# A change to a kernel

A Trainium2 kernel in raw Bass. Each change is traced through the code before it is run; then its result is given, and at the end why.

## The inputs

From the reference program:

~~~python
D_MODEL = 1024
BATCH = 1
SEQ = 1024
DEPTH = 1
DEC_BATCH = 8
DEC_SEQ = 4
PAST_LEN = 8192
PAGE_SIZE = 128
D_MIX = D_MODEL
D_CONV = D_MIX // 2
D_LRU = D_MIX - D_CONV
CONV_GROUPS = 8
LRU_HEADS = 8
LRU_HEAD_DIM = D_LRU // LRU_HEADS
CONV_WIDTH = 31
LRU_CONV_WIDTH = 4
LRU_C = 8.0
D_FF = 2816
D_PLE = 256
D_IN = 2 * D_CONV + 2 * D_LRU
EPS = 1e-6
FFN_RES_WEIGHT = 0.5
kernel_name = "hymba_conformer_rglru_macaron_step"
~~~

The reference program's inputs, by name, type and shape:

~~~text
x_prompt: float32 [1, 1024, 1024]
x_sample: float32 [8, 4, 1024]
cache_conv: float32 [1, 8, 30, 512]
state_lru_conv: float32 [1, 8, 3, 512]
state_lru_h: float32 [1, 8, 512]
p_prompt: float32 [1, 1, 1024, 256]
p_sample: float32 [1, 8, 4, 256]
ffn1_pre_g: float32 [1, 1024]
ffn1_post_g: float32 [1, 1024]
ffn1_w_gu: float32 [1, 1024, 5632]
ffn1_w_down: float32 [1, 2816, 1024]
mix_pre_g: float32 [1, 1024]
mix_post_g: float32 [1, 1024]
w_in: float32 [1, 1024, 2048]
conv_w: float32 [1, 31, 512]
conv_b: float32 [1, 512]
conv_norm_g: float32 [1, 512]
lru_conv_w: float32 [1, 4, 512]
lru_conv_b: float32 [1, 512]
lru_wa: float32 [1, 8, 64, 64]
lru_ba: float32 [1, 512]
lru_wx: float32 [1, 8, 64, 64]
lru_bx: float32 [1, 512]
lru_lambda: float32 [1, 512]
w_out: float32 [1, 1024, 1024]
ffn2_pre_g: float32 [1, 1024]
ffn2_post_g: float32 [1, 1024]
ffn2_w_gu: float32 [1, 1024, 5632]
ffn2_w_down: float32 [1, 2816, 1024]
ple_norm_g: float32 [1, 1024]
ple_w_gate: float32 [1, 1024, 1024]
ple_w_proj: float32 [1, 256, 1024]
ple_post_g: float32 [1, 1024]
~~~

## The kernel

This version passes the check below. Parts that the changes do not touch are left out, as marked.

~~~python
from contextlib import ExitStack
import concourse.bass as bass
from concourse import mybir
F32 = mybir.dt.float32
F32R = mybir.dt.float32r
ALU = mybir.AluOpType
ACT = mybir.ActivationFunctionType
P = 128
D = 1024
KT = D // P
FF = 2816
NJ = 4
# ... lines 13 to 20 left out
CH, LH = CW - 1, LW - 1
# ... lines 22 to 30 left out
G = 2
NI = FF // P // G
WIDE = 256
HALF = KT * WIDE // 2
# ... lines 35 to 38 left out
VECTORS = [("ffn1_pre_g", 8), ("ffn1_post_g", 8), ("mix_pre_g", 8), ("mix_post_g", 8),
# ... lines 40 to 45 left out
NROWS = sum(n for _, n in VECTORS)
# ... lines 47 to 50 left out
def ring_plan():
# ... lines 52 to 63 left out
    put("params")
# ... lines 65 to 126 left out
TILES = [t for _, _, t in NORMS]
# ... lines 128 to 130 left out
def square_order():
    out = []
    for i, t in enumerate(TILES):
# ... lines 134 to 136 left out
        elif i != SEAM_POST:
# ... lines 138 to 182 left out
RING, RING_N = ring_plan()
# ... lines 184 to 186 left out
def gate_at(f, i, c):
    if isinstance(i, int) and i == 0 and c == NC - 1:
        return RING["ffn", f] + (4 + KT) * c
    return RING["ffn", f] + 4 * c
def down_at(f, i, c):
    if isinstance(i, int) and i == 0 and f == 1 and c < NC - 1:
# ... lines 193 to 196 left out
def gate_tile(f, i, c, t):
    if isinstance(i, int) and (f, i) == (0, 0):
        return RING["first", c, t]
    if isinstance(i, int) and (f, i, c) == (1, 0, 2):
        return RING["ffn", f] + 4 * 2 + KT + EARLY + t
    if isinstance(i, int) and i == NI - 1:
        return RING["ffn", f] + ((0, 1, 2, 3), (4, 13, 14, 15), (16, 25, 26, 27))[c][t]
    return gate_at(f, i, c) + t
def down_tile(f, i, c, m):
    if isinstance(i, int) and (f, i, c) == (1, 0, 1) and m >= EARLY:
        return RING["ffn", f] + 4 * 3 + KT + m
    if isinstance(i, int) and i == NI - 1:
# ... lines 209 to 212 left out
def build(nc, a, out):
    ctx = ExitStack()
    with ctx:
# ... lines 216 to 234 left out
        w_hi = [tile(f"w_hi{s}", [P, KT * WIDE], F32R) for s in range(2)]
        wl_at = [at[0], at[0] + 4 * KT * WIDE]
        w_lo = [tile(f"w_lo{s}", [P, KT * WIDE], F32R) for s in range(2)]
        raw = tile("raw", [P, KT * WIDE])
# ... lines 239 to 243 left out
        ident_r = tile("ident", [P, P], F32R)
        ident = ident_r[:, :].bitcast(F32)
        ones = tile("ones", [P, 2])
        params = tile("params", [P, 3 * P])
# ... lines 248 to 257 left out
        rawd, rawd_at, _ = place("rawd", [P, G * D])
# ... lines 259 to 265 left out
        rows = place("rows", [P, 3 * P], offset=wd_at)[0]
# ... lines 267 to 318 left out
        ps_aux = ctx.enter_context(nc.psum_tensor("ps_aux", [P, 2, 512], F32))
# ... lines 320 to 335 left out
        def y_piece(c, h):
# ... lines 337 to 342 left out
            return raw[:, 512 * (h - 3):512 * (h - 3) + 512]
# ... lines 344 to 348 left out
        def vec(name, k):
            return params[:, ROW[name] + k:ROW[name] + k + 1]
# ... lines 351 to 356 left out
        def st_in(j, r0, r1):
            return params[:, 2 * P + 32 * j + r0:2 * P + 32 * j + r1]
        def sem(name):
            return ctx.enter_context(nc.semaphore(name))
# ... lines 361 to 364 left out
        psum_free = sem("psum_free")
        aux_full = sem("aux_full")
        aux_free = sem("aux_free")
        raw_in = [sem(f"raw_in{h}") for h in range(2)]
        wide_hi = sem("wide_hi")
        wide_lo = sem("wide_lo")
# ... lines 371 to 404 left out
        gw_hi_done = sem("gw_hi_done")
        gw_lo_done = sem("gw_lo_done")
        xc_done = sem("xc_done")
        xc_hi_done = sem("xc_hi_done")
        xc_lo_done = sem("xc_lo_done")
        lru_act = sem("lru_act")
        lru_gain = sem("lru_gain")
        lru_sqrt = sem("lru_sqrt")
        scan_done = sem("scan_done")
        gelu_done = sem("gelu_done")
        yb_done = sem("yb_done")
        yb_hi_done = sem("yb_hi_done")
        yb_lo_done = sem("yb_lo_done")
        cn_done = sem("cn_done")
        cn_silu = sem("cn_silu")
        yc_lo_done = sem("yc_lo_done")
        conv_out = [sem(f"conv_out{j}") for j in range(NJ)]
        states_out = sem("states_out")
        p_read = sem("p_read")
        pt_hi = sem("pt_hi")
        gate_sig = sem("gate_sig")
# ... lines 426 to 431 stand in the diff
        gu_src = [a[f"ffn{f}_w_gu"][0].rearrange("(k p) (s i n) -> s i p k n", p=P, s=2, n=WIDE)
                  for f in (1, 2)]
        down_src = [a[f"ffn{f}_w_down"][0].rearrange("(i t p) n -> i p t n", t=G, p=P)
                    for f in (1, 2)]
        win_src = a["w_in"][0].rearrange("(k p) (u n) -> u p k n", p=P, n=WIDE)
        wout_src = a["w_out"][0].rearrange("(k p) (u n) -> u p k n", p=P, n=WIDE)
        pg_src = a["ple_w_gate"][0].rearrange("(k p) (u n) -> u p k n", p=P, n=WIDE)
        IN_UNITS = [0, 2, 1, 3, 4, 5, 6, 7]
        def wide_src(v):
            if v < WIDE0["mix"]:
                return gu_src[0][v % 2, v // 2]
            if v < WIDE0["mix"] + 8:
                return win_src[IN_UNITS[v - WIDE0["mix"]]]
            if v < WIDE0["ffn2"]:
                return wout_src[(v - WIDE0["mix"]) % 4]
            if v < WIDE0["ple"]:
                v -= WIDE0["ffn2"]
                return gu_src[1][v % 2, v // 2]
            return pg_src[(v - WIDE0["ple"]) % 4]
        def wide_gain(v):
            if v < WIDE0["mix"]:
# ... lines 453 to 484 left out
        def load_rows(eng, half):
            for name, n in VECTORS[8 * half:8 * half + 8]:
                src = a[name] if name != "lru_conv_w" else a[name][0]
                eng.dma_start(rows[ROW[name]:ROW[name] + n, 0:P],
                              src.rearrange("a (k p) -> (a k) p", p=P)).then_inc(rows_in, 16)
            if half == 0:
                return
            eng.dma_start(rows[0:CW * NJ, P:2 * P],
                          a["conv_w"][0].rearrange("a (k p) -> (a k) p", p=P)).then_inc(rows_in, 16)
            eng.dma_start(st_rows[0:NB * LH, :],
                          a["state_lru_conv"][0].rearrange("b w n -> (b w) n")).then_inc(rows_in, 16)
            eng.dma_start(st_rows[NB * LH:NB * LH + NB, :], a["state_lru_h"][0]).then_inc(rows_in, 16)
        FIRST = NORM["conv", 0]
        GATED = 2 * FIRST
        LAST_GATED = AUX["i", 11] + 1 - GATED
        def aux_gated(n):
            return n - GATED + 1
        def inverse(i):
            b = 4 * (POS[i] % 2)
            return std[:, b:b + 3]
# ... lines 505 to 520 stand in the diff
                v0, d0 = WIDE0[f"ffn{f + 1}"], NI * f
                load_down(d0, down_src[f][0])
                load_wide(v0 + 2)
                load_wide(v0 + 3)
                with eng.Fori(1, NI - 1) as i:
                    load_down(i + d0, down_src[f][i])
                    load_wide(i * 2 + (v0 + 2), gu_src[f][0, i + 1])
                    load_wide(i * 2 + (v0 + 3), gu_src[f][1, i + 1])
                load_down(d0 + NI - 1, down_src[f][NI - 1])
                load_wide(v0 + 2 * NI)
                if f == 0:
                    load_wide(v0 + 2 * NI + 1)
            def store(c, h):
                q, half = h % 3, h // 3
                lo, r0, to = C * c + P * q - tokens(c, h), C * c + P * q, slice(512 * half, 512 * half + 512)
                n = P - lo
                if c == 2 and h > 2:
                    eng.wait_ge(last_rows, h - 2)
                else:
                    eng.wait_ge(psum_free, RING["y", c, h] + 1)
                if c == 2 and q == 2:
                    n = LAST - 2 * P
                    eng.dma_start(out["y_sample"].rearrange("b t n -> (b t) n")[:, to],
                                  y_piece(c, h)[lo + n:P, :]).then_inc(y_out[c], 16)
                eng.dma_start(out["y_prompt"][0, r0:r0 + n, to], y_piece(c, h)[lo:lo + n, :]
# ... lines 546 to 554 stand in the diff
                    eng.wait_ge(taps_out, 16 * 2 * NJ)
                    eng.wait_ge(toep_zero, t + 1)
                else:
                    eng.wait_ge(aux_full, AUX["conv", t - 2] + 1)
                j, s = divmod(t, CSLOT)
                for q in range(4):
                    src = toep_dram[P * j + BLK * q + CG * s:P * j + BLK * q + CG * s + CG
                                    ].rearrange("c h p n -> p (c h) n")
                    eng.dma_start(toep(t)[BLK * q:BLK * q + BLK, :, :, BLK * q:BLK * q + BLK
                                          ].rearrange("p cc b n -> p (cc b) n"), src
                                  ).then_inc(toep_in[t % 2], 16)
            load_wide(WIDE0["mix"] + 2)
            eng.wait_ge(gate_zero, 1)
            for g, name in enumerate(("lru_wa", "lru_wx")):
                w = a[name][0].rearrange("(j two) r n -> two r j n", two=2)
                for half in range(2):
                    eng.dma_start(gate_raw[64 * half:64 * half + 64, g, :, 64 * half:64 * half + 64],
                                  w[half]).then_inc(gate_in, 16)
            load_toep(0)
            load_wide(WIDE0["mix"] + 3)
            load_toep(1)
            load_wide(WIDE0["mix"] + 4)
            for t in range(2, 6):
                load_toep(t)
            load_wide(WIDE0["mix"] + 5)
            for t in range(6, 10):
                load_toep(t)
            load_wide(WIDE0["mix"] + 6)
            for t in range(10, 4 * CSLOT):
                load_toep(t)
            for v in range(WIDE0["mix"] + 7, WIDE0["mix"] + 11):
                load_wide(v)
# ... lines 587 to 591 left out
            for v in range(WIDE0["mix"] + 11, WIDE0["ffn2"] + 2):
                load_wide(v)
# ... lines 594 to 609 left out
            load_wide(WIDE0["ple"] + 1)
            for v in range(WIDE0["ple"] + 2, N_WIDE):
                load_wide(v)
# ... lines 613 to 621 left out
        def _(eng):
            eng.memset(ident[:, :], 0.0).then_inc(const_ready, 1)
# ... lines 624 to 628 left out
            eng.affine_select(out=ident_r[:, :], in_=ident[:, :], compare_op=ALU.not_equal, fill=1.0,
# ... lines 630 to 692 left out
        def _(eng):
# ... lines 694 to 703 left out
            def wide(s, k, t):
                sl = slice(k * WIDE + t * P, k * WIDE + t * P + P)
                return w_hi[s][:, sl], w_lo[s][:, sl]
            def tile_product(dst, s, t, c, mid=None, xs=(x_hi, x_lo), halves=None):
                for k in range(KT):
                    if halves is not None and k % 4 == 0:
                        eng.wait_ge(wide_lo, halves + k // 4 + 1)
# ... lines 711 to 717 left out
            def start_products(c, ts, mid=None):
                dsts = [bank(RING["first", c, t]) for t in ts]
                for k in range(KT):
                    if c == 0 and k % 4 == 0 and ts[0] != 3:
                        eng.wait_ge(wide_lo, ts[0] + k // 4 + 1)
# ... lines 723 to 731 left out
            def norm_sum(name, c):
# ... lines 733 to 737 left out
                elif i > 0:
# ... lines 739 to 741 left out
                scale = ones[:, 0:1] if TILES[i] == KT else ones[:, 1:2]
                for q in range(3):
                    t0 = min(P * q, C - P)
                    mm = eng.matmul(ps_aux[:, n % 2, q:q + 1], ssum[:, i % 2, t0:t0 + P],
                                    scale, start=True, stop=True)
                mm.then_inc(aux_full, 1)
            def norm_spread(name, c):
# ... lines 749 to 753 left out
                elif i > 0:
                    eng.wait_ge(spread_out, POS[i])
                for q in range(3):
                    t0 = min(P * q, C - P)
                    mm = eng.transpose(ps_aux[:, n % 2, t0:t0 + P],
                                       inverse(i)[:, q:q + 1].broadcast_to([P, P]), ident[:, :])
                mm.then_inc(aux_full, 1)
            def down_products(f, i, c, ms=range(KT), mid=None):
                Q = NI * NC * G * f
                eng.wait_ge(a_lo_done, i * (NC * G) + (Q + 2 * c + 2))
                for m in ms:
# ... lines 765 to 767 left out
                    for t in range(G):
                        sl = slice(t * D + m * P, t * D + m * P + P)
                        mm = passes(dst, wd_hi[:, sl], wd_lo[:, sl], a_hi(c, t),
# ... lines 771 to 774 left out
            def last_downs(f, mid):
                i, c = NI - 1, NC - 1
                done = i * (NC * G) + NI * NC * G * f + 2 * c
                def half(m, t):
# ... lines 779 to 781 left out
                    sl = slice(t * D + m * P, t * D + m * P + P)
                    mm = passes(ps[:, off % BANKS, 0:C], wd_hi[:, sl], wd_lo[:, sl],
# ... lines 784 to 796 left out
            def gate_products(f, i, c, mid=None, ts=range(4)):
                for t in ts:
                    s, h = SPECS[t]
                    by_half = isinstance(i, int) and (f, i) == (1, 0) and c == 0 and h == 0
# ... lines 801 to 806 left out
            def wide_ready(f, i, s):
                eng.wait_ge(wide_lo, i * 4 + (2 * WIDE0[f"ffn{f + 1}"] + 2 * (s + 1)))
# ... lines 809 to 839 left out
                        norm_sum(post, 1)
                    if m == 6:
                        norm_spread(post, 1)
                gate_products(f, i, 0)
                gate_products(f, i, 1, ts=(0,))
                down_ready(f, i)
                down_products(f, i, 0)
                gate_products(f, i, 1, in_gates, (1, 2, 3))
                gate_products(f, i, 2, ts=(0,))
                down_products(f, i, 1)
                gate_products(f, i, 2, in_gates, (1, 2, 3))
                last_downs(f, in_downs)
            def to_features(src, n, c, k):
                dst = bank(n)
                for q in range(3):
                    w = min(P, C - P * q)
                    mm = eng.transpose(dst[:, P * q:P * q + w],
                                       src(3 * c + q)[0:w, k * P:k * P + P], ident[0:w, 0:w])
                mm.then_inc(psum_full, 1)
            def features(c, ks):
                if c < NC:
# ... lines 861 to 871 stand in the diff
                mm = eng.transpose(dst[:, 2 * P + 32 * j:2 * P + 32 * j + 32],
# ... lines 873 to 883 stand in the diff
                        features(c + 1, (4 + k // 4,))
                def fourth(k):
                    if k in (2, 5):
                        features(c + 1, (6 + k // 4,))
                start_products(c, (0, 1), first_sums)
                features(c + 1, range(4))
                start_products(c, (2,), third)
                start_products(c, (3,), fourth)
            down_ready(0, 0)
            for c in range(NC):
                down_products(0, 0, c)
            with eng.Fori(1, NI - 1) as i:
                ffn_step(0, i)
            ffn_last(0, "post1", "pre2")
            def vg_group(c, ns, mid=None):
                dsts = [bank(RING["vg", c, n]) for n in ns]
                for k in range(KT):
                    if k % 2 == 0:
                        eng.wait_ge(x_lo_done, PAIRS * c + k // 2 + 1)
                    for dst, n in zip(dsts, ns):
                        wh, wl = wide(n // 2, k, n % 2)
# ... lines 905 to 915 left out
            def vg_part(c, ns, q):
                eng.wait_ge(x_lo_done, PAIRS * c + q + 1)
                for n in ns:
# ... lines 919 to 926 left out
                    elif (q, n) == (1, 1):
# ... lines 928 to 942 left out
            def lru_gates(x):
                j, c, t = lru_tile(x)
                for g, which in enumerate("ri"):
                    n = AUX[which, x]
                    eng.wait_ge(aux_free, aux_gated(n - 2))
                    passes(ps_aux[:, n % 2, 0:C], gw_hi[:, g, j, :], gw_lo[:, g, j, :],
# ... lines 949 to 958 left out
            def conv_begin(t):
# ... lines 960 to 963 left out
                elif t == 1:
# ... lines 965 to 971 left out
            def conv_part(t, ccs):
                j, s = divmod(t, CSLOT)
                n = AUX["conv", t]
                for cc in ccs:
                    if cc == 0:
                        conv_begin(t)
                    dst = ps_aux[:, n % 2, cc * NOUT:cc * NOUT + NOUT]
# ... lines 979 to 996 left out
            def pair_part(p, t, k):
# ... lines 998 to 1005 left out
                elif slot is not None:
                    conv_part(slot, (k,))
            for p in range(6):
                u, c = 4 + p // NC, p % NC
                if c == 0:
                    eng.wait_ge(wide_lo, 2 * (WIDE0["mix"] + u + 1))
# ... lines 1012 to 1035 left out
            for j in range(NJ):
                mm = eng.transpose(ps[0:36, n % BANKS, j * P:j * P + P], st_out[:, j, :], ident[:, :])
# ... lines 1038 to 1099 left out
            def ple_proj(c, n):
                q = n % 4
                for t in range(2):
                    dst = bank(RING["ple", c, q, 2 + t])
                    for k in range(PT):
                        sl = slice(k * D + (2 * q + t) * P, k * D + (2 * q + t) * P + P)
                        mm = passes(dst, wd_hi[:, sl], wd_lo[:, sl], a_hi(c, k),
# ... lines 1107 to 1111 left out
            def to_tokens(c, hs):
                for h in hs:
                    t0, dst = tokens(c, h), bank(RING["y", c, h], 512)
                    for k in range(4):
# ... lines 1116 to 1120 left out
                        mm = eng.transpose(dst[:, k * P:k * P + P], acc[:, kk, t0:t0 + P], ident[:, :])
                    mm.then_inc(psum_full, 1)
            def x_to_tokens(c, hs):
                for h in hs:
                    t0, dst = tokens(c, h), bank(RING["x", c, h], 512)
                    for k in range(4):
                        kk, to = 4 * (h // 3) + k, slice(k * P, k * P + P)
                        eng.matmul(dst[:, to], x_hi[:, kk, t0:t0 + P], ident_r[:, :], start=True,
                                   stop=False)
                        mm = eng.matmul(dst[:, to], x_lo[:, kk, t0:t0 + P], ident_r[:, :],
# ... lines 1131 to 1165 left out
            to_tokens(1, range(6))
            ple_gates(*PLE_SEQ[11], ts=(0,))
            to_tokens(0, range(3))
            ple_gates(*PLE_SEQ[11], ts=(1,))
            ple_proj(*PLE_SEQ[11])
            to_tokens(0, range(3, 6))
            norm_sum("post4", 2)
            to_tokens(2, range(3))
            x_to_tokens(2, range(3, 6))
            to_tokens(2, range(3, 6))
        @block.scalar
        def _(eng):
            own = [0]
            def done(ins):
                own[0] += 1
                ins.then_inc(act_own, 1)
                eng.wait_ge(act_own, own[0])
            def split_half(v, h, s=None, gain=None, last_use=None, waited=False):
                if s is None:
                    s, gain = v % 2, wide_gain(v)
                if last_use is None and v >= 2 and not waited:
# ... lines 1187 to 1200 stand in the diff
                    split_half(v, h)
            def split_down(d, last_use=None):
                if last_use is not None:
                    eng.wait_ge(psum_full, last_use)
                eng.wait_ge(rawd_in, d * 16 + 16)
                eng.activation(wd_hi[:, :], rawd[:, :], ACT.Copy).then_inc(down_hi, 1)
            def square(i, m, src, src_sem=None, count=None, offset=0.0):
                if src_sem is not None:
                    eng.wait_ge(src_sem, count)
                if m == 0:
                    if i > 1:
                        eng.wait_ge(aux_full, AUX["norm", i - 2] + 1)
                    dst = ssum[:, i % 2, :]
                else:
                    n = ADD_AT[i, m]
                    if n >= SQ:
                        eng.wait_ge(add_done, n - SQ + 1)
                    dst = sq[:, n % SQ, :]
                eng.activation(dst, src, ACT.Square, bias=offset).then_inc(sq_done, 1)
            def mean(name, c):
                i = NORM[name, c]
# ... lines 1222 to 1225 left out
                eng.activation(std[:, 8:11], ps_aux[:, n % 2, 0:3], ACT.Identity, bias=eps_t[:, :]
                               ).then_inc(mean_done, 1)
            def spread(name, c):
# ... lines 1229 to 1231 left out
                eng.activation(rstd_tile(i), ps_aux[:, n % 2, 0:C], ACT.Copy).then_inc(spread_out, 1)
# ... lines 1233 to 1236 left out
            def pair_hi(c, x0, src, q):
                eng.wait_ge(x_new, x0 + PAIRS * c + q + 1)
                eng.activation(x_hi[:, 2 * q:2 * q + 2, cols(c)], src(c, 2 * q, 2), ACT.Copy
# ... lines 1240 to 1244 left out
            def silu(f, i, c, h):
# ... lines 1246 to 1248 left out
                if f or not isinstance(i, int) or i or c:
                    eng.wait_ge(prod_done, q - 1)
                eng.activation(tmp_s[:, h, :], tmp_g[:, h, :], ACT.Silu).then_inc(silu_done, 1)
            def hidden_hi(f, i, c, h):
                R, Q = RING["ffn", f], NI * NC * G * f
                eng.wait_ge(prod_done, NC * G * i + (Q + 2 * c + h + 1))
                if not isinstance(i, int) or i:
                    eng.wait_ge(psum_full, STEP * i + (R - STEP + 4 * NC + KT * (c + 1)))
                eng.activation(a_hi(c, h), tmp_a[:, h, :], ACT.Copy).then_inc(a_hi_done, 1)
            def hidden_chunk(f, i, c, next_half, hook=None):
# ... lines 1259 to 1264 left out
                last = isinstance(i, int) and (i == NI - 1 or f == 1)
# ... lines 1266 to 1275 left out
            def halves(f, i):
                def next_half(s, h):
                    V = WIDE0[f"ffn{f + 1}"]
                    if isinstance(i, int) and i == NI - 1:
                        split_half(V + 2 * NI + s, h)
                    else:
                        split_half(i * 2 + (V + 2 + s), h, s, f"ffn{f + 1}_pre_g",
                                   i * STEP + (gate_tile(f, i, 2, 1 + 2 * s) + 1))
                return next_half
            def down_hi_part(f, i):
                split_down(i + NI * f, None if isinstance(i, int) and i == 0
# ... lines 1287 to 1327 left out
                mean(pre, 0)
                post_square(f, post, 1, 3)
                post_square(f, post, 1, 4)
                hidden_hi(f, i, 2, 1)
                for m in range(5, KT):
                    post_square(f, post, 1, m)
                half(0, 1)
                spread(pre, 0)
                mean(post, 1)
                spread(post, 1)
                half(1, 0)
                pair(1, 0)
                half(1, 1)
            def feature(c, ks):
                for k in ks:
                    n = RING["xT", c, k]
                    eng.wait_ge(psum_full, n + 1)
                    eng.activation(x_hi[:, k, cols(c)], ps[:, n % BANKS, 0:C], ACT.Copy)
                    square(NORM["pre1", c], k, ps[:, n % BANKS, 0:C])
            load_x(eng, 0)
            load_rows(eng, 0)
# ... lines 1349 to 1363 stand in the diff
                    hidden_chunk(0, 0, c, None,
                                 lambda at: at == "u0" and feature(c + 1, range(4, KT)))
                else:
                    hidden_chunk(0, 0, c, halves(0, 0), lambda at: at == "g0" and down_hi_part(0, 0))
            eng.wait_ge(half_done, 1)
            eng.activation(sp[:, 1, :], sp[:, 0, :], ACT.Exp).then_inc(sp_act, 1)
            for h in range(2):
                halves(0, 0)(1, h)
            eng.wait_ge(rev_done, 2)
            for j in range(NJ):
                for half in range(2):
                    first = rev[:, j, 2 * BLK * half + BLK - 1:2 * BLK * half + BLK]
                    rows_of = bass.AP(tensor=first.tensor, offset=first.offset,
                                      ap=[first.ap[0], [-1, BLK], [1, BLK]])
                    eng.dma_start(toep_dram[P * j:P * j + P, half, :, :], rows_of
                                  ).then_inc(taps_out, 16)
            with eng.Fori(1, NI - 1) as i:
                ffn_step(0, i)
            ffn_last(0, "post1", "pre2", 0)
            def p_features(c):
                for k in range(PT):
                    n = RING["pT", c, k]
                    eng.wait_ge(psum_full, n + 1)
                    eng.activation(a_hi(c, k), ps[:, n % BANKS, 0:C], ACT.Copy
# ... lines 1388 to 1414 left out
            split_half(WIDE0["mix"] + 2, 0, waited=True)
# ... lines 1416 to 1421 left out
            split_half(WIDE0["mix"] + 2, 1, waited=True)
# ... lines 1423 to 1426 left out
            eng.activation(gw_hi[:, :, :, :], gate_raw[:, :, :, :], ACT.Copy).then_inc(gw_hi_done, 1)
            split_wide(WIDE0["mix"] + 3)
            def conv_evict(t):
# ... lines 1430 to 1434 left out
                src = ps_aux[:, n % 2, 0:CG * NOUT].rearrange("p (cc m) -> p m cc", cc=CG)
                eng.activation(zt[:, 0:SEQ // BLK, CG * s:CG * s + CG], src[:, 2 * NB:NOUT, :],
                               ACT.Copy)
                eng.activation(zt[:, SEQ // BLK:, CG * s:CG * s + CG], src[:, 0:2 * NB:2, :],
                               ACT.Copy).then_inc(aux_free, 1)
# ... lines 1440 to 1447 left out
            def lru_high(p):
                eng.wait_ge(xc_done, 2 * p + 2)
                eng.activation(xc_hi[:, :, :], xc[:, :, :], ACT.Copy).then_inc(xc_hi_done, 1)
            def lru_gates(p):
                if p:
                    eng.wait_ge(lru_mul, p)
                for x in (2 * p, 2 * p + 1):
                    j, t = lru_tile(x)[0], x % 2
                    for which, dst, bias in (("r", lru_r, "lru_ba"), ("i", lru_i, "lru_bx")):
# ... lines 1457 to 1460 left out
                        eng.activation(dst[:, t, :], ps_aux[:, n % 2, 0:C], ACT.Sigmoid,
                                       bias=vec(bias, j)).then_inc(aux_free, 1)
            def lru_decay(p):
                for x in (2 * p, 2 * p + 1):
                    j, t = lru_tile(x)[0], x % 2
                    eng.wait_ge(aux_free, aux_gated(AUX["r", x]))
                    eng.activation(lru_a(p)[:, t, :], lru_r[:, t, :], ACT.Exp, scale=sp[:, 6, j:j + 1]
                                   ).then_inc(lru_act, 1)
                for x in (2 * p, 2 * p + 1):
                    j, t = lru_tile(x)[0], x % 2
                    eng.wait_ge(lru_act, 5 * p + t + 1)
                    eng.activation(lru_r[:, t, :], lru_r[:, t, :], ACT.Tanh, scale=sp[:, 7, j:j + 1]
# ... lines 1473 to 1481 left out
            for p in range(1, 6):
# ... lines 1483 to 1486 left out
                if p == 4:
                    split_half(WIDE0["mix"] + 6, 0)
# ... lines 1489 to 1494 left out
                if p == 4:
                    split_half(WIDE0["mix"] + 6, 1)
# ... lines 1497 to 1503 left out
            def yb_hi(n):
# ... lines 1505 to 1508 left out
                eng.activation(y_hi[:, NJ + j, cols(c)], ge[:, n % 3, :], ACT.Copy
                               ).then_inc(yb_hi_done, 1)
            def conv_squares(c):
                for j in range(NJ):
                    square(NORM["conv", c], j, conv_row(j)[:, cols(c)], conv_back, 2 * NJ,
                           vec("conv_b", j))
            def conv_silu(c):
                for j in range(NJ):
                    eng.wait_ge(cn_done, NJ * c + j + 1)
                    done(eng.activation(conv_row(j)[:, cols(c)], conv_row(j)[:, cols(c)], ACT.Silu,
                                        scale=vec("conv_norm_g", j)))
                    eng.activation(y_hi[:, j, cols(c)], conv_row(j)[:, cols(c)], ACT.Copy
# ... lines 1521 to 1562 left out
            def oc_copy(c, m):
# ... lines 1564 to 1570 left out
                eng.activation(oc_tile(c, m)[:, 0, :], ps[:, n % BANKS, 0:C], ACT.Copy
# ... lines 1572 to 1623 left out
            split_half(WIDE0["ffn2"] + 1, 0)
            pre3_pair(1, 2)
            split_half(WIDE0["ffn2"] + 1, 1)
# ... lines 1627 to 1631 left out
            def first_down(c, m):
# ... lines 1633 to 1637 left out
                eng.activation(acc_tile(c, m)[:, 0, :], ps[:, n % BANKS, 0:C], ACT.Copy
# ... lines 1639 to 1684 left out
            def to_rows(what, c, hs):
                for h in hs:
                    n = RING[what, c, h]
                    if h == 3 and c == 0:
                        eng.wait_ge(wide_lo, 2 * N_WIDE)
                    eng.wait_ge(psum_full, n + 1)
                    if (what, c) == ("x", 2) and h > 2:
                        eng.activation(y_piece(c, h), ps[:, n % BANKS, :], ACT.Copy).then_inc(x_rows, 1)
                        continue
                    eng.wait_ge(psum_free, n)
                    eng.activation(y_piece(c, h), ps[:, n % BANKS, :], ACT.Copy).then_inc(psum_free, 1)
            def gained(c, ms=range(KT)):
                for b in ms:
                    m = out_tiles(c)[b]
                    z = acc[:, m, cols(c)]
                    eng.activation(z, z, ACT.Copy, scale=vec("ple_post_g", m)).then_inc(y_gain, 1)
# ... lines 1701 to 1763 left out
        def _(eng):
            own = [0]
            def mark(ins):
                own[0] += 1
                ins.then_inc(dve_own, 1)
                return own[0]
            def done(ins):
                mark(ins)
                eng.wait_ge(dve_own, own[0])
            def bank(n):
                eng.wait_ge(psum_full, n + 1)
                return ps[:, n % BANKS, 0:C]
            def bank_at(reg, n):
                eng.wait_ge(psum_full, reg + (n + 1))
                return ps[:, n % BANKS, 0:C]
            def split_tile(v, k, s=None, gain=None):
                if s is None:
                    s, gain = v % 2, wide_gain(v)
                h = k // 4
                if k % 4 == 0:
                    eng.wait_ge(wide_hi, v * 2 + (h + 1))
                    if gain is None:
                        sl = slice(h * HALF, (h + 1) * HALF)
                        eng.tensor_tensor(w_lo[s][:, sl], raw[:, sl], f32(w_hi[s][:, sl]),
                                          ALU.subtract).then_inc(wide_lo, 1)
# ... lines 1789 to 1795 stand in the diff
            def split_half(v, h):
                for k in range(4 * h, 4 * h + 4):
                    split_tile(v, k)
            def split_wide(v):
                for h in range(2):
                    split_half(v, h)
            def split_down(d):
                eng.wait_ge(down_hi, d + 1)
                eng.tensor_tensor(wd_lo[:, :], rawd[:, :], f32(wd_hi[:, :]), ALU.subtract
                                  ).then_inc(down_lo, 1)
            def add_square(i, m):
                n = ADD_AT[i, m]
                eng.wait_ge(sq_done, SQ_AT[i, m] + 1)
                if n:
                    eng.wait_ge(add_done, n)
                eng.tensor_tensor(ssum[:, i % 2, :], ssum[:, i % 2, :], sq[:, n % SQ, :],
                                  ALU.add
                                  ).then_inc(add_done, 1)
            def add_squares(name, c):
                i = NORM[name, c]
                for m in range(1, TILES[i]):
# ... lines 1817 to 1834 left out
            def apply_pair(post, c, x0, src, gain, pre, q, mid=None, lows=None):
# ... lines 1836 to 1839 left out
                n = mark(eng.tensor_tensor(two, two, r.unsqueeze(1).broadcast_to([P, 2, C]),
# ... lines 1841 to 1844 left out
                for h in range(2):
                    t = src(c, m + h)[:, 0, :]
                    n = mark(eng.scalar_tensor_tensor(t, t, gain(m + h),
# ... lines 1848 to 1860 left out
            def scaled(f, i, c, h, up):
# ... lines 1862 to 1864 left out
                if f or not isinstance(i, int) or i or c:
# ... lines 1866 to 1868 left out
            def hidden(f, i, c, h):
# ... lines 1870 to 1873 left out
                if f or not isinstance(i, int) or i or c:
# ... lines 1875 to 1882 left out
            def hidden_chunk(f, i, c, next_tile, hook=None):
                hook = hook or (lambda at: None)
                if isinstance(i, int) and i == 0:
# ... lines 1886 to 1892 left out
                last = isinstance(i, int) and (i == NI - 1 or f == 1)
# ... lines 1894 to 1905 left out
            def tiles(f, i):
                def next_tile(s, k):
                    V = WIDE0[f"ffn{f + 1}"]
                    if isinstance(i, int) and i == NI - 1:
# ... lines 1910 to 1913 left out
            def down(f, i, c, m):
                off = down_tile(f, i, c, m)
                src = bank_at(i * STEP, off)
                if isinstance(i, int) and i == 0:
# ... lines 1918 to 1942 left out
            def ffn_last(f, post, pre, x0):
# ... lines 1944 to 1951 left out
                def low(c):
                    hidden_lo(f, i, c, 0)
                    hidden_lo(f, i, c, 1)
# ... lines 1955 to 1962 left out
                low(0)
# ... lines 1964 to 1973 left out
                low(1)
# ... lines 1975 to 2002 left out
                for k in range(KT):
                    tiles(f, i)(0, k)
                for m in (2, 3, 4):
                    down(f, i, 2, m)
                pair(1, 0)
                down(f, i, 2, 5)
                for k in range(4):
                    tiles(f, i)(1, k)
                down(f, i, 2, 6)
                down(f, i, 2, 7)
                if f == 1:
                    return
                pair_low(pre, 1, x0, acc_tile, 0)
                for k in range(4, KT):
                    tiles(f, i)(1, k)
                    add_square(NORM[post, 2], k - 3)
            def p_features(c):
                for k in range(PT):
                    n = RING["pT", c, k]
                    eng.wait_ge(pt_hi, PT * c + k + 1)
# ... lines 2023 to 2033 stand in the diff
            def constants():
                lam = params[:, ROW["lru_lambda"]:ROW["lru_lambda"] + NJ]
                done(eng.tensor_scalar(sp[:, 2, :], lam, -1.0, None, ALU.mult))
                eng.tensor_tensor(sp[:, 0, :], sp[:, 2, :], lam, ALU.min).then_inc(half_done, 1)
                for f in range(2):
                    g0 = ROW[f"ffn{f + 1}_post_g"]
                    done(eng.tensor_scalar(half_g[:, KT * f:KT * f + KT], params[:, g0:g0 + KT], 0.5,
                                           None, ALU.mult))
            def reverse_taps():
                done(eng.memset(rev[:, :, :], 0.0))
                taps = params[:, P:P + CW * NJ].rearrange("p (t j) -> p j t", j=NJ)
                eng.tensor_copy(rev[:, :, BLK - 1:BLK - 1 + CW], taps[:, :, ::-1]
                                ).then_inc(rev_done, 1)
                eng.tensor_copy(rev[:, :, 2 * BLK:2 * BLK + CW - 1], taps[:, :, CW - 2::-1]
                                ).then_inc(rev_done, 1)
            def softplus():
                eng.wait_ge(sp_act, 1)
                done(eng.tensor_scalar(sp[:, 3, :], sp[:, 1, :], 2.0, None, ALU.add))
                done(eng.reciprocal(sp[:, 4, :], sp[:, 3, :]))
                done(eng.tensor_tensor(sp[:, 3, :], sp[:, 1, :], sp[:, 4, :], ALU.mult))
# ... lines 2054 to 2056 left out
                    done(eng.tensor_tensor(sp[:, 5, :], sp[:, 5, :], sp[:, 4, :], ALU.mult))
                    done(eng.tensor_scalar(sp[:, 5, :], sp[:, 5, :], 1.0 / d, None, ALU.add))
                done(eng.tensor_tensor(sp[:, 5, :], sp[:, 5, :], sp[:, 3, :], ALU.mult))
                done(eng.tensor_scalar(sp[:, 2, :], sp[:, 2, :], 0.0, None, ALU.max))
                done(eng.scalar_tensor_tensor(sp[:, 5, :], sp[:, 5, :], 2.0, sp[:, 2, :], ALU.mult,
                                              ALU.add))
                done(eng.tensor_scalar(sp[:, 6, :], sp[:, 5, :], -8.0, None, ALU.mult))
                done(eng.tensor_scalar(sp[:, 7, :], sp[:, 5, :], 8.0, None, ALU.mult))
            def low(c, k):
                n = RING["xT", c, k]
                eng.wait_ge(sq_done, SQ_AT[NORM["pre1", c], k] + 1)
                eng.tensor_tensor(x_lo[:, k, cols(c)], ps[:, n % BANKS, 0:C],
                                  f32(x_hi[:, k, cols(c)]), ALU.subtract
                                  ).then_inc(psum_free, 1)
            def low_and_sum(c, ks):
                for k in ks:
                    low(c, k)
                    if k:
                        add_square(NORM["pre1", c], k)
            def behind_gates(c, at):
                if at == "g1":
# ... lines 2078 to 2094 stand in the diff
                hidden_chunk(0, 0, c, None, lambda at: behind_gates(c + 1, at))
            hidden_chunk(0, 0, 2, tiles(0, 0), lambda at: at == "g0" and split_down(0))
            constants()
            down_sums(0, 0)
            softplus()
            reverse_taps()
            with eng.Fori(1, NI - 1) as i:
                ffn_step(0, i)
            ffn_last(0, "post1", "pre2", 0)
            glu_n = [0]
            def parts(c):
                return C if c < 2 else LAST
            def new_tokens(j):
                return gsrc[j % 2][:, SEQ:].rearrange("p (b t) -> p b t", b=NB)[:, :, 0:DEC]
            def put_g(c, j, src, r, op_in1=None):
                w = parts(c)
                ins = eng.tensor_tensor(gsrc[j % 2][:, C * c:C * c + w], src[:, 0:w],
                                        r[:, 0:w], ALU.mult)
                if c == 2:
                    ins = eng.tensor_tensor(
                        new_tokens(j),
                        src[:, w:C].rearrange("p (b t) -> p b t", b=NB),
                        r[:, w:C].rearrange("p (b t) -> p b t", b=NB), ALU.mult)
                ins.then_inc(psum_free, 1)
# ... lines 2119 to 2128 left out
            def glu_mult(k, c, j):
# ... lines 2130 to 2132 left out
                ins = eng.tensor_tensor(dst, dst, glu[:, k % 2, 0:w], ALU.mult)
                if c == 2:
                    dst = new_tokens(j)
                    ins = eng.tensor_tensor(
                        dst, dst, glu[:, k % 2, w:C].rearrange("p (b t) -> p b t", b=NB), ALU.mult)
                ins.then_inc(glu_done, 1)
# ... lines 2139 to 2179 left out
            split_half(WIDE0["mix"] + 2, 1)
# ... lines 2181 to 2225 left out
            def lru_front(x):
# ... lines 2227 to 2230 left out
                if c == 0:
                    mark(eng.memset(ux_p[:, t, 0:LH], 0.0))
                    mark(eng.tensor_copy(
# ... lines 2234 to 2240 left out
                ins = eng.tensor_tensor(ux_p[:, t, LH:LH + w], src[:, 0:w], r[:, 0:w], ALU.mult)
                if c == 2:
                    ins = eng.tensor_tensor(
                        ux_s[:, t, :, LH:LH + DEC], src[:, w:C].rearrange("p (b t) -> p b t", b=NB),
                        r[:, w:C].rearrange("p (b t) -> p b t", b=NB), ALU.mult)
                ins.then_inc(psum_free, 1)
# ... lines 2247 to 2249 left out
                for tap in range(LW):
                    wt = params[:, ROW["lru_conv_w"] + tap * NJ + j:][:, 0:1]
# ... lines 2252 to 2257 left out
                    for dst, s_ in pieces:
                        if tap == 0:
                            ins = eng.tensor_scalar(dst, s_, wt, vec("lru_conv_b", j), ALU.mult,
                                                    ALU.add)
                        else:
                            ins = eng.scalar_tensor_tensor(dst, s_, wt, dst, ALU.mult, ALU.add)
                        if tap < LW - 1:
                            mark(ins)
                ins.then_inc(xc_done, 1)
# ... lines 2267 to 2289 left out
            def lru_scan(x):
# ... lines 2291 to 2297 left out
                ins = eng.tensor_tensor_scan(hs[:, j, C * c:C * c + w], lru_a(x // 2)[:, t, 0:w],
                                             lru_i[:, t, 0:w], first, ALU.mult, ALU.add)
                if c == 2:
                    mark(ins)
                    for b in range(NB):
                        o = LAST + DEC * b
                        ins = eng.tensor_tensor_scan(
                            hs[:, j, C * c + o:C * c + o + DEC], lru_a(x // 2)[:, t, o:o + DEC],
                            lru_i[:, t, o:o + DEC], st_in(j, 24 + b, 25 + b), ALU.mult, ALU.add)
                    done(ins)
                    n_st = LH + NB * LH
                    eng.tensor_copy(st_out[:, j, n_st:n_st + 1], hs[:, j, SEQ - 1:SEQ])
                    ins = eng.tensor_copy(
                        st_out[:, j, n_st + 1:n_st + 1 + NB],
                        hs[:, j, SEQ:TOK].rearrange("p (b t) -> p b t", b=NB)[:, :, DEC - 1])
                ins.then_inc(scan_done, 1)
# ... lines 2314 to 2319 left out
            for p in range(1, 6):
# ... lines 2321 to 2328 left out
                if p == 4:
                    split_half(WIDE0["mix"] + 6, 0)
# ... lines 2331 to 2334 left out
                if p == 4:
                    split_half(WIDE0["mix"] + 6, 1)
# ... lines 2337 to 2355 left out
            def conv_scale(c):
                r = rstd("conv", c)
                for j in range(NJ):
                    eng.scalar_tensor_tensor(conv_row(j)[:, cols(c)], conv_row(j)[:, cols(c)],
                                             vec("conv_b", j), r, ALU.add, ALU.mult
# ... lines 2361 to 2425 left out
            mix_gain = lambda m: vec("mix_post_g", m)
# ... lines 2427 to 2500 left out
            def finish(c, q):
                apply_pair("post4", c, None, acc_tile, lambda m: vec("ple_post_g", m), None, q)
# ... lines 2503 to 2519 left out
            split_half(WIDE0["ple"] + 1, 1)
# ... lines 2521 to 2588 left out
def kernel(**inputs):
# ... lines 2590 to 2593 left out
    arrays, ins, outs = {}, {}, {}
    for name in _INS:
        arr = _np.ascontiguousarray(inputs[name])
        arrays[f"in_{name}_dram"] = arr
        ins[name] = nc.dram_tensor(f"in_{name}_dram", arr.shape, mybir.dt.from_np(arr.dtype),
                                   kind="ExternalInput").ap()
    for i, (name, shape) in enumerate(_OUTS):
        outs[name] = nc.dram_tensor(f"out_{i}_dram", shape, F32, kind="ExternalOutput").ap()
    build(nc, ins, outs)
    r = _run(nc, [arrays], core_ids=[0])
    return tuple(r.results[0][f"out_{i}_dram"] for i in range(len(_OUTS)))
~~~

## The check

Each version is built for the chip and then run in the instruction-level simulator with its race detector on. The run must end, and the outputs must be finite and agree with the reference within bounds. A version can fail by a data race, a semaphore race, a deadlock, NaN or inf, wrong values, a read of memory that it has not written, or a refusal by the build. The simulator fills memory that was never written with NaN and refuses most reads of bytes that still belong to an earlier tile. The race detector takes semaphore waits and drains, with what follows from them, as order. Queue order serves between TensorE's matmuls and transposes, except in the row-tile case below; on another engine it does not order a compute instruction's write after an earlier compute instruction's read, whatever the distance. It also counts as data races, when nothing orders them, two engines on one PSUM bank and 32-partition quadrant, reads included; two matmuls from different row tiles of one tiling mode into one bank and quadrant; and two Pool instructions in which different Q7 cores both read or both write the same 16 partitions, the cores being counted from each operand's start partition. A wait on an engine's compute instruction covers its earlier compute instructions. Most reads of SBUF or PSUM bytes last written under another tensor's name are refused, padding included.

## Change 1, to the kernel above

~~~diff
--- before.py
+++ after.py
@@ -426,6 +426,9 @@
         y_fin = sem("y_fin")
         y_gain = sem("y_gain")
         last_rows = sem("last_rows")
+        gains_full = sem("gains_full")
+        gains_out = sem("gains_out")
+        ahead_in = [sem(f"ahead_in{h}") for h in range(2)]
         x_rows = sem("x_rows")
         y_out = [sem(f"y_out{c}") for c in range(NC)]
         block = ctx.enter_context(nc.Block())
@@ -505,16 +508,19 @@
         @block.sync
         def _(sp_eng):
             eng = sp_eng
-            def load_wide(v, src=None):
+            def load_wide(v, src=None, ahead=False):
                 src = wide_src(v) if src is None else src
+                to = rawd if ahead else raw
                 for h in range(2):
-                    if not isinstance(v, int) or v > 0:
+                    if not ahead and (not isinstance(v, int) or v > 0):
                         eng.wait_ge(wide_lo, v * 2 + (h - 1))
-                    eng.dma_start(raw[:, h * HALF:(h + 1) * HALF].rearrange(
+                    eng.dma_start(to[:, h * HALF:(h + 1) * HALF].rearrange(
                         "p (k n) -> p k n", n=WIDE), src[:, 4 * h:4 * h + 4]
-                        ).then_inc(raw_in[h], 16)
+                        ).then_inc(ahead_in[h] if ahead else raw_in[h], 16)
             def load_down(d, src):
-                if not isinstance(d, int) or d > 0:
+                if isinstance(d, int) and d == 0:
+                    eng.wait_ge(wide_lo, 4)
+                else:
                     eng.wait_ge(down_lo, d)
                 eng.dma_start(rawd[:, :].rearrange("p (t n) -> p t n", t=G), src).then_inc(rawd_in, 16)
             def ffn_loads(f):
@@ -546,9 +552,9 @@
                               ).then_inc(y_out[c], 16)
             load_rows(eng, 1)
             load_wide(0)
+            load_wide(1, ahead=True)
             load_x(eng, 1)
             load_x(eng, 2)
-            load_wide(1)
             ffn_loads(0)
             def load_toep(t):
                 if t < 2:
@@ -861,11 +867,17 @@
                     eng.wait_ge(x_read[c], 48 + 16 * (c == 2))
                     for k in ks:
                         to_features(piece, RING["xT", c, k], c, k)
+            def turn(count):
+                for n in range(count):
+                    eng.transpose(ps_aux[:, 0, 0:P], ident[:, :], ident[:, :])
             eng.wait_ge(const_ready, 6)
+            turn(26)
             features(0, range(4))
+            turn(16)
             eng.wait_ge(rows_in, 16 * (len(VECTORS) + 3))
             dst = bank(RING["params"], 512)
-            eng.transpose(dst[:, 0:NROWS], rows[0:NROWS, 0:P], ident[0:NROWS, 0:NROWS])
+            eng.transpose(ps_aux[:, 1, 0:NROWS], rows[0:NROWS, 0:P], ident[0:NROWS, 0:NROWS]
+                          ).then_inc(gains_full, 1)
             eng.transpose(dst[:, P:P + CW * NJ], rows[0:CW * NJ, P:2 * P],
                           ident[0:CW * NJ, 0:CW * NJ])
             for j in range(NJ):
@@ -873,11 +885,12 @@
                                    st_rows[0:32, j * P:j * P + P], ident[0:32, 0:32])
             mm.then_inc(psum_full, 1)
             features(0, range(4, KT))
+            turn(22)
             for c in range(NC):
                 def first_sums(k):
-                    if k == 4:
+                    if k == (4 if c else 5):
                         norm_sum("pre1", c)
-                    if k == 6:
+                    if k == (6 if c else KT - 1):
                         norm_spread("pre1", c)
                 def third(k):
                     if k in (2, 5):
@@ -1187,14 +1200,20 @@
                     last_use = wide_last_use(v - 2)
                 if last_use is not None and h == 0:
                     eng.wait_ge(psum_full, last_use)
-                eng.wait_ge(raw_in[h], v * 16 + 16)
+                unit = rawd if isinstance(v, int) and v == 1 else raw
+                if isinstance(v, int) and v == 1:
+                    eng.wait_ge(ahead_in[h], 16)
+                elif isinstance(v, int) and v == 0:
+                    eng.wait_ge(raw_in[h], 16)
+                else:
+                    eng.wait_ge(raw_in[h], v * 16)
                 if gain is None:
                     sl = slice(h * HALF, (h + 1) * HALF)
                     eng.activation(w_hi[s][:, sl], raw[:, sl], ACT.Copy).then_inc(wide_hi, 1)
                     return
                 for k in range(4 * h, 4 * h + 4):
                     sl = slice(k * WIDE, (k + 1) * WIDE)
-                    ins = eng.activation(w_hi[s][:, sl], raw[:, sl], ACT.Copy, scale=vec(gain, k))
+                    ins = eng.activation(w_hi[s][:, sl], unit[:, sl], ACT.Copy, scale=vec(gain, k))
                 ins.then_inc(wide_hi, 1)
             def split_wide(v):
                 for h in range(2):
@@ -1349,15 +1368,15 @@
             eng.wait_ge(const_ready, 6)
             eng.activation(std[:, 7:8], ones[:, 0:1], ACT.Silu)
             feature(0, range(4))
-            eng.wait_ge(psum_free, RING["params"] + 1)
+            eng.wait_ge(gains_out, 1)
             split_half(0, 0)
             split_half(0, 1)
             feature(0, range(4, KT))
+            eng.wait_ge(psum_free, RING["params"] + 1)
             split_half(1, 0)
+            split_half(1, 1)
             for c in range(NC):
                 mean("pre1", c)
-                if c == 0:
-                    split_half(1, 1)
                 spread("pre1", c)
                 if c < 2:
                     feature(c + 1, range(4))
@@ -1789,7 +1808,8 @@
                 if gain is None:
                     return
                 sl = slice(k * WIDE, (k + 1) * WIDE)
-                ins = eng.scalar_tensor_tensor(w_lo[s][:, sl], raw[:, sl], vec(gain, k),
+                unit = rawd if isinstance(v, int) and v == 1 else raw
+                ins = eng.scalar_tensor_tensor(w_lo[s][:, sl], unit[:, sl], vec(gain, k),
                                                f32(w_hi[s][:, sl]), ALU.mult, ALU.subtract)
                 if k % 4 == 3:
                     ins.then_inc(wide_lo, 1)
@@ -2023,11 +2043,15 @@
                     eng.tensor_tensor(a_lo(c, k), ps[:, n % BANKS, 0:C],
                                       f32(a_hi(c, k)), ALU.subtract
                                       ).then_inc(psum_free, 1)
+            def gains():
+                eng.wait_ge(gains_full, 1)
+                eng.tensor_copy(params[:, 0:NROWS], ps_aux[:, 1, 0:NROWS]
+                                ).then_inc(gains_out, 1)
             def vectors():
                 eng.wait_ge(psum_full, RING["params"] + 1)
                 src = ps[:, RING["params"] % BANKS, :]
                 width = 2 * P
-                n = mark(eng.tensor_copy(params[:, 0:NROWS], src[:, 0:NROWS]))
+                eng.wait_ge(gains_out, 1)
                 n = mark(eng.tensor_copy(params[:, P:P + CW * NJ], src[:, P:P + CW * NJ]))
                 eng.tensor_copy(params[:, width:3 * P], src[:, width:3 * P]).then_inc(psum_free, 1)
                 eng.wait_ge(dve_own, n)
@@ -2078,17 +2102,19 @@
                     low_and_sum(c, range(6))
                 if at == "u0":
                     low_and_sum(c, (6, 7))
-            for k in range(4):
+            for k in range(3):
                 low(0, k)
+            gains()
+            low(0, 3)
             vectors()
             add_square(0, 1)
             split_half(0, 0)
             split_half(0, 1)
+            add_square(0, 2)
+            add_square(0, 3)
             for k in range(4, KT):
                 low(0, k)
-                add_square(0, k - 2)
-            add_square(0, 6)
-            add_square(0, 7)
+                add_square(0, k)
             split_half(1, 0)
             split_half(1, 1)
             for c in range(2):
~~~

### Trace

1. Hunks in order.
- Semaphores `gains_full`, `gains_out`, `ahead_in[0..1]` are added.
- `load_wide(..., ahead)` can target `rawd` and count on `ahead_in`; `load_down(0)` now waits `wide_lo` 4.
- Sync order becomes wide 0, wide 1 into `rawd`, x 1, x 2, `ffn_loads`.
- PE: `turn` writes `ps_aux[:, 0, 0:P]` 26, 16 and 22 times; the gains transpose moves to `ps_aux` bank 1.
- `first_sums` for chunk 0 moves to k = 5 and 7.
- ACT `split_half` reads `rawd` for v = 1, and the `raw_in` counts drop by 16 for v >= 2.
- ACT start-up waits `gains_out` first, `psum_free` later; both halves of wide 1 precede `mean`.
- DVE `split_tile` reads `rawd` for v = 1; `gains()` is new; `vectors` drops its first copy; the add order changes.

2. Sizes of the borrowed buffer. `raw` is [P, KT*WIDE] = 8*256 = 2048 floats; `rawd` is [P, G*D] = 2*1024 = 2048 floats. The half is 1024 columns in both, so `to[:, h * HALF:(h + 1) * HALF]` fits and views as 4 x 256. Wide 1 is written as `rawd` and read as `rawd`, so the name agrees.

3. Does `load_down(0)` overwrite wide 1 in `rawd` too soon? It waits `wide_lo` 4. Increments: DVE `split_half(0, 0)` and `(0, 1)` give 1 and 2, `split_half(1, 0)` and `(1, 1)` give 3 and 4. The fourth follows both DVE reads of `rawd`. ACT's reads are covered because each DVE half waits `wide_hi` v*2+h+1, that is 3 and 4, raised by ACT's last activation of that half. Both readers are finished before the overwrite. Loop trips and f = 1 (d = NI) take the `else` and wait `down_lo` d, as before.

4. Does anything else occupy `rawd` when the ahead load arrives with no wait? The earlier code wrote `rawd` from `load_down(0)` after `load_wide(1)`, which waited `wide_lo` 1 and 2. Those counts did not order PE's `features(0, range(4, KT))` or any reading of x chunks 1 and 2, so x pieces in `rawd` would already have raced. `rows` is placed at `wd_at`, not at `rawd_at`. The placement of `st_rows` and of other early buffers lies in left-out lines and is not decided here; nothing printed puts one over `rawd`.

5. `raw_in` counts. The h-th semaphore rises to 16 with v = 0, then v = 2 makes 32, v = 3 makes 48. The waits are 16 for v = 0 and v*16 for the rest: 32, 48, and in `Fori` the same expression. For v = 1 the wait is `ahead_in[h]` 16, raised by one DMA only. Can two DMAs on one `raw_in` be in flight and mix? `load_wide(2)` waits `wide_lo` 3 and 4, after wide 0 was consumed in both halves; `load_wide(3)` waits 5 and 6, after wide 2's halves. Each half therefore has one load outstanding, and the raw overwrite is ordered behind its readers.

6. Gains through `ps_aux` bank 1. PE: `gains_full` is raised by the transpose itself, which the Trainium skill's PSUM page requires of a completion signal. DVE `gains()` waits it, copies PSUM fp32 to `params`, and raises `gains_out`. ACT waits `gains_out` before `split_half(0, 0)` reads `vec(gain, k)`. DVE's own later scalar read of `params` is a same-engine read after write; `eng.wait_ge(gains_out, 1)` in `vectors` precedes it. The `mark` count follows Python, so the dropped mark leaves `dve_own` consistent, and the `dve_own` wait still covers the taps copy.

7. Bank conflicts on `ps_aux`. `turn` uses bank 0 and `gains()` reads bank 1; separate banks do not collide. The two banks come from [P, 2, 512] fp32. What of the next PE write to bank 1? `norm_sum` needs the squares' sums, whose `add_done` increments DVE issues after `gains()`; `norm_spread` needs GpSimd's inverse, later still. The exact waits sit in left-out lines, but the sum data itself is produced there. A DVE wait covers the earlier `gains()` read. The last `turn(22)` precedes `norm_sum` on the PE queue, where order serves. All the turn operands are 128-row, so row tiles agree; the gains transpose shares its bank with no other open write.

8. Are `turn`'s operands written? It stands after `eng.wait_ge(const_ready, 6)`, and `ident` is used there already by `features`. Output is fp32 into PSUM, legal for a transpose, and nothing accumulates on those bytes.

9. Ring counts. `psum_full` for the params slot still rises once, on `mm`. `psum_free` rises once each from `low(0, 0..3)` and once from `vectors`, in ring order: `gains()` between `low(0, 2)` and `low(0, 3)` adds none. ACT's delayed wait `RING["params"] + 1` still comes before `split_half(1, 0)`.

10. Deadlock walk. ACT does features 0..3 and waits `gains_out`. DVE, after `low(0, 2)`, waits `gains_full`; PE reaches that after `turn(16)` and `rows_in`, needing neither ACT's later work nor DVE's. DVE then finishes `low(0, 3)`, `vectors`, add 1 and wide 0 while ACT makes `wide_hi` 1 and 2. PE's params transposes and `features(0, range(4, KT))` do not wait on wide 1.

11. Square ring. ACT squares 1..3 have n = 0..2; the earlier order, with `low(0, 3)` before any add, could only run if SQ >= 3. Square m has n = m-1 and needs `add_done` n-SQ+1. With SQ = 3: m = 4 needs 1, m = 5 needs 2, m = 6 needs 3, m = 7 needs 4. DVE adds 1..3 before `low(0, 4)`, and add 4 before `low(0, 5)`. Adds still go 1 to 7, matching `wait_ge(add_done, n)`.

12. Does moving wide 1 ahead of `mean` close a cycle? ACT's wide 1 needs only `ahead_in` and `psum_free`; DVE's needs only `wide_hi`. PE in `start_products(0, (0, 1))` waits `wide_lo` 1 and 2, runs `norm_sum` at k = 5 after add 7, then `norm_spread` at k = 7 after ACT `mean` and GpSimd's inverse. None of these is held by PE. Sync blocks at `wide_lo` 4 only after x 1 and x 2 are issued. The rows buffer at `wd_at` is overwritten by ACT `split_down` after `rawd_in` 16, itself after `wide_lo` 4, which follows `vectors` and so the params transposes.

13. Weighing: no fault follows from the printed lines. The riskiest new access is the unwaited DMA of wide 1 into `rawd`; its reuse is closed by `eng.wait_ge(wide_lo, 4)`, with only unseen aliasing left as doubt. The forecast is a pass.

Verdict before the run: it passes the check (chance of passing: 83 in 100).

### Result

The version passed the check.

## Why change 1 passed

A near version failed with a data race:

~~~text
PsumBankConflict: PSUM bank conflict (core 0): PE WRITE(ps_aux) and the earlier DVE READ(ps_aux) both use PSUM bank 7, partitions 0-31, and nothing orders them: the earlier instruction is DVE instruction #4 and engine PE is only synchronized with DVE instructions through #3.
Prior Instruction I-9659 : DVE TensorCopy wait:S[gains_full]>=1 out=[dt.float32@params_63_set:[[384, 128], [1, 104]]] in=[dt.float32@ps_aux_set+512:[[1024, 128], [1, 104]]]  update:S[gains_out]++1
[cut]
~~~

From that version to this one:

~~~diff
--- before.py
+++ after.py
@@ -870,5 +870,5 @@
             def turn(count):
                 for n in range(count):
-                    eng.transpose(ps_aux[:, n % 2, 0:P], ident[:, :], ident[:, :])
+                    eng.transpose(ps_aux[:, 0, 0:P], ident[:, :], ident[:, :])
             eng.wait_ge(const_ready, 6)
             turn(26)
~~~

The change could most easily have broken at DVE's new read in `gains()`, `eng.tensor_copy(params[:, 0:NROWS], ps_aux[:, 1, 0:NROWS]`. After `features(0, range(4, KT))`, PE runs `turn(22)` with no wait for `gains_out`. The passing line `eng.transpose(ps_aux[:, 0, 0:P], ident[:, :], ident[:, :])` keeps every dummy transpose in the other bank of `ps_aux`.

The near version differs only in `n % 2`, so its odd turns write bank index 1. Its message names the DVE copy that waits `gains_full` and reads `ps_aux_set+512`. It is DVE instruction #4, after `low(0, 0)` to `low(0, 2)`, and PE is synchronized only through #3. The message, as far as it is printed, does not name the PE instruction; an odd turn of `turn(22)` is likely, since `turn(26)` and `turn(16)` precede the gains transpose and so the copy.

The rule comes from the message and from the Trainium skill's PSUM page: two engines must be ordered on one PSUM bank and 32-partition quadrant, even at different addresses. The page measured `PSUM_COLLISION` for TensorE writes against VectorE reads. The near version on a chip: not run.

The next real PE writes to `ps_aux`, in `norm_sum` and `norm_spread`, depend on sums that DVE adds after `gains()`; the waits that would order the first of them are left out.

The trace in hindsight. Step 7 decided it: "`turn` uses bank 0 and `gains()` reads bank 1; separate banks do not collide." Step 1 is false in "the add order changes": adds run 1 to 7 before and after, and only their places among the other DVE work move. Step 12 is false in "None of these is held by PE": `mean` reads the `ps_aux` values that PE's `norm_sum` writes, though that is earlier on PE's own queue, so no cycle follows. Steps 4, 7, 11 and 12 rest partly on left-out lines: aliasing of `rawd`, waits of the norm helpers, `ADD_AT` and `SQ`, and what lies at `wd_at`. The pass settles those doubts for the simulated run.

To carry over. When filler TensorE work is added beside a new VectorE read of PSUM, list every bank that the filler writes. Check that each is either a different bank or 32-partition quadrant from the read, or ordered before or after it by a wait or what follows from one.
